# A change to a kernel

A Trainium2 kernel in Tile for eight cores. Each change is traced through the code before it is run; then its result is given, and at the end why.

## The inputs

From the reference program:

~~~python
D_MODEL = 1024
BATCH = 1
SEQ = 256
DEPTH = 2
CTX_LEN = 256
GRID_W = 64
Q_BLOCK = 128
ROPE_BASE = 10000.0
NORM_EPS = 1e-6
MLA_HEADS = 8
MLA_NOPE = 64
MLA_ROPE = 32
MLA_V = 64
Q_LORA = 256
KV_LORA = 128
MLA_WIDTH = MLA_HEADS * MLA_V
CONV_CH = 512
CONV_WIDTH = 31
DIFF_HEADS = 4
DIFF_HD = 64
DIFF_WIDTH = DIFF_HEADS * 2 * DIFF_HD
N_BRANCH = 3
IN_SPLITS = (Q_LORA, KV_LORA, MLA_ROPE, 2 * CONV_CH, DIFF_WIDTH, DIFF_WIDTH, DIFF_WIDTH, N_BRANCH * D_MODEL)
IN_COLS = Q_LORA + KV_LORA + MLA_ROPE + 2 * CONV_CH + 3 * DIFF_WIDTH + N_BRANCH * D_MODEL
N_GROUPS = 4
EXPERTS_PER_GROUP = 8
N_EXPERTS = N_GROUPS * EXPERTS_PER_GROUP
TOP_K_IN_GROUP = 2
EXPERT_FF = 256
kernel_name = 'hybrid_mla_conformer_diffattn_hmoe_block'
~~~

The reference program's inputs, by name, type and shape, before any split over the cores:

~~~text
x: bfloat16 [1, 256, 1024]
c: bfloat16 [1, 1024]
ctx: bfloat16 [1, 256, 1024]
c_ctx: bfloat16 [1024]
w_ada: bfloat16 [2, 1024, 6144]
b_ada: bfloat16 [2, 6144]
norm1_g: bfloat16 [2, 1024]
w_in: bfloat16 [2, 1024, 6048]
q_norm_g: bfloat16 [2, 256]
w_uq: bfloat16 [2, 256, 768]
kv_norm_g: bfloat16 [2, 128]
w_ukv: bfloat16 [2, 128, 1024]
conv_w: bfloat16 [2, 31, 512]
conv_b: bfloat16 [2, 512]
conv_ln_g: bfloat16 [2, 512]
conv_ln_b: bfloat16 [2, 512]
lam_q1: bfloat16 [2, 64]
lam_k1: bfloat16 [2, 64]
lam_q2: bfloat16 [2, 64]
lam_k2: bfloat16 [2, 64]
diff_subln_g: bfloat16 [2, 128]
w_o_mla: bfloat16 [2, 512, 1024]
w_o_conv: bfloat16 [2, 512, 1024]
w_o_diff: bfloat16 [2, 512, 1024]
w_out: bfloat16 [2, 1024, 1024]
norm2_g: bfloat16 [2, 1024]
w_rg: bfloat16 [2, 1024, 4]
b_rg: bfloat16 [2, 4]
w_re: bfloat16 [2, 1024, 32]
b_re: bfloat16 [2, 32]
w_gate: bfloat16 [2, 32, 1024, 256]
w_up: bfloat16 [2, 32, 1024, 256]
w_down: bfloat16 [2, 32, 256, 1024]
final_g: bfloat16 [1024]
~~~

## The kernel

This version passes the check below. Parts that the changes do not touch are left out, as marked.

~~~python
import math
import numpy as np
from concourse import mybir
import concourse.bass as bass
F32 = mybir.dt.float32
BF = mybir.dt.bfloat16
FH = mybir.dt.float16
I32 = mybir.dt.int32
ACT = mybir.ActivationFunctionType
ALU = mybir.AluOpType
AX = mybir.AxisListType
GROUPS = [list(range(8))]
EPS = 1e-6
HS = 1.0 / 16.0
BIG = 1000.0
CAP = (16, 12)
C_GLU, C_DQ, C_DK, C_DV, C_G = 416, 1440, 1952, 2464, 2976
def input_shard_spec():
    ax = ("core_a", "core_b", "hbm")
    return {
        "x": (None, ax, None),
        "ctx": (None, ax, None),
        "w_ada": (None, None, ax),
        "b_ada": (None, ax),
    }
# ... lines 26 to 29 left out
    def ang(rot):
        n = rot // 4
        inv = (np.float32(10000.0) ** (-np.arange(n, dtype=np.float32) / np.float32(n))).astype(np.float32)
        return np.concatenate([row[:, None] * inv, col[:, None] * inv], axis=-1).astype(np.float32)
# ... lines 34 to 50 left out
def kernel(tc, ins, outs):
    nc = tc.nc
    V, S, T, PL, SY = nc.vector, nc.scalar, nc.tensor, nc.gpsimd, nc.sync
# ... lines 54 to 62 left out
    with ExitStack() as st:
# ... lines 64 to 70 left out
        class _WK:
            def tile(self, shape, dt, name):
                n = int(np.prod(shape[1:])) * (4 if dt == F32 else 2)
                if n > 1024:
                    return fp_.tile(shape, dt, name=name, tag="f")
                return hp_.tile(shape, dt, name=name, tag="h")
        wk = _WK()
        def stream(shape, src, dep=None):
            t = wsp.tile(shape, BF, name="wst", tag="ws")
            after(SY.dma_start(out=t[:], in_=src), dep)
            return t
        one = st.enter_context(tc.sbuf_pool(name="one", bufs=1))
        sm = st.enter_context(tc.sbuf_pool(name="sm", bufs=2))
        psp = st.enter_context(tc.psum_pool(name="psp", bufs=4))
        psa = st.enter_context(tc.psum_pool(name="psa", bufs=2))
        def ps(shape, dt=F32, name="ps"):
            return psp.tile(shape, dt, name=name, tag="b")
        S.preload_act_table_set("natural_log_exp_and_others")
        def after(ins, dep):
            if dep is not None:
                tc.add_manual_dep(ins.ins, dep.ins.name, mybir.DependencyInfo(mybir.DependencyClass.Sync, mybir.DependencyReason.DATA), reason="paced load")
        def sigmoid(out, x):
            P = x.shape[0]
            V.tensor_scalar(out, x, -44.0, None, op0=ALU.max)
            S.activation(out, out, ACT.Exp, scale=-1.0)
            S.activation(out, out, ACT.Ln, bias=ones[0:P, 0:1])
            S.activation(out, out, ACT.Exp, scale=-1.0)
        def ordered_pe():
            return tc.manual_schedule(engines={mybir.EngineType.PE})
        def ordered():
            E = mybir.EngineType
            return tc.manual_schedule(engines={E.PE, E.DVE, E.Activation, E.Pool})
        def gather(dst, src, pattern):
            with tc.collective(replica_groups=GROUPS, shared_outs=[dst], sems=1) as cc:
                inc = cc.remote_dma_broadcast_einops(dst, src, remote_sem=cc.sems[0], repeat=pattern)
                cc.wait_inc(cc.sems[0], inc, acquire=[dst])
        def a2a(dst, src, pattern, sizes=None):
            with tc.collective(replica_groups=GROUPS, shared_outs=[dst], sems=1) as cc:
                inc = cc.remote_dma_broadcast_einops(dst, src, remote_sem=cc.sems[0], rearrange=pattern, sizes=sizes)
                cc.wait_inc(cc.sems[0], inc, acquire=[dst])
        xrow = wk.tile([64, 1024], BF, name="xrow")
        rows = cst.tile([128, 128], BF, name="rows")
        rowb = cst.tile([128, 128], BF, name="rowb")
        rows64 = cst.tile([64, 64], BF, name="rows64")
        identb = cst.tile([128, 128], BF, name="identb")
        ident = cst.tile([128, 128], F32, name="ident")
# ... lines 117 to 120 left out
        def addrows(eng, tile, key, ap, at, n, base=0):
            off[key] = base + at
            eng.dma_start(out=tile[at : at + n, :], in_=ap)
# ... lines 124 to 129 left out
        def load_ada(l, dep=None):
            wada[l] = [stream([128, 8, 256], ins["w_ada"][l][:, 256 * i : 256 * i + 256].rearrange("(k p) c -> p k c", p=128), dep) for i in range(3)]
# ... lines 132 to 135 left out
        identh = cst.tile([128, 128], FH, name="identh")
        V.tensor_copy(identh[:], identb[:])
        V.tensor_copy(ident[:], identb[:])
        ones = cst.tile([128, 128], F32, name="ones")
        V.memset(ones[:], 1.0)
        eps = cst.tile([128, 1], F32, name="eps")
        V.memset(eps[:], EPS)
        vec = cst.tile([128, 256], F32, name="vec")
        cs = cst.tile([128, 8, 2, 2], FH, name="cs")
        xT = cst.tile([128, 8, 64], F32, name="xT")
        def prologue():
# ... lines 147 to 150 left out
            cth = cst.tile([128, 16], F32, name="cth")
# ... lines 152 to 163 left out
        v64 = cst.tile([64, 64], F32, name="v64")
        nlam = cst.tile([128, 2], F32, name="nlam")
        def load_late():
            addrows(SY, rowb, "qn", ins["q_norm_g"].rearrange("l (k p) -> (l k) p", p=128), 0, 4, 128)
            addrows(SY, rowb, "kvn", ins["kv_norm_g"][:, :], 4, 2, 128)
            addrows(SY, rowb, "n2", ins["norm2_g"].rearrange("l (k p) -> (l k) p", p=128), 6, 16, 128)
            addrows(SY, rowb, "fin", ins["final_g"].rearrange("(k p) -> k p", p=128), 22, 8, 128)
            addrows(SY, rowb, "sub", ins["diff_subln_g"][:, :], 30, 2, 128)
            for i, k in enumerate(("conv_b", "conv_ln_g", "conv_ln_b")):
                SY.dma_start(out=rows64[i * 16 : (i + 1) * 16, :], in_=ins[k].rearrange("l (k p) -> (l k) p", p=64))
            for i, k in enumerate(("lam_q1", "lam_k1", "lam_q2", "lam_k2")):
                SY.dma_start(out=rows64[48 + 2 * i : 50 + 2 * i, :], in_=ins[k][:, :])
        def late_vectors():
# ... lines 177 to 182 left out
            lamp = cst.tile([64, 4], F32, name="lamp")
# ... lines 184 to 187 left out
            lame = cst.tile([128, 4], F32, name="lame")
# ... lines 189 to 192 left out
        ropet = cst.tile([112, 2, 256], F32, name="ropet")
        roped = ropet[0:64]
        ropea = ropet
        ropek = cst.tile([48, 2, 64], F32, name="ropek")
        disp = cst.tile([64, 112], F32, name="disp")
        finr = cst.tile([32, 1024], BF, name="finr")
        def load_tables(dep):
            after(SY.dma_start(out=finr[:], in_=ins["final_g"][:].unsqueeze(0).to_broadcast([32, 1024])), dep)
            after(SY.dma_start(out=roped, in_=roped_d[:, :, :]), dep)
            after(SY.dma_start(out=ropea[64:112], in_=ropea_d[:, :, :]), dep)
            after(SY.dma_start(out=disp[:], in_=disp_d[:, :]), dep)
        def rsqrt(out, ss, n):
            P = ss.shape[0]
            S.activation(out, ss, ACT.Ln, scale=1.0 / n, bias=eps[0:P])
            S.activation(out, out, ACT.Exp, scale=-0.5)
        def bc(ap, axis, shape):
            return ap.unsqueeze(axis).to_broadcast(shape)
        adai = {}
        def ada_mm(l):
            aps = ps([128, 6, 4])
            for j in range(6):
                for k in range(8):
                    T.matmul(aps[:, j, :], wada[l][j // 2][:, k, (j % 2) * 128 : (j % 2) * 128 + 128], cs[:, k, :, :], start=(k == 0), stop=(k == 7))
            return aps
        def ada_send(l, aps):
            asb = sm.tile([128, 6, 4], F32, name="asb")
            V.tensor_copy(asb[:], aps[:])
            own = sm.tile([128, 2, 6], F32, name="aown")
            for s in range(2):
                V.tensor_tensor(own[:, s, :], asb[:, :, s], asb[:, :, 2 + s], op=ALU.add)
                o = off["bada"] + l * 6
                V.tensor_tensor(own[:, s, :], own[:, s, :], vec[:, o : o + 6], op=ALU.add)
            allc = one.tile([128, 8, 12], F32, name=f"adag{l}")
            gather(allc[:], own[:].rearrange("p s j -> p (s j)"), "R p f -> S p R f")
            return allc
        def ada_recv(l, allc):
            ada = one.tile([128, 2, 48], F32, name=f"ada{l}")
# ... lines 230 to 233 left out
            def scale(nm, q, g):
                sc = one.tile([128, 2, 8], F32, name=f"sc{l}{nm}")
                gv = vec[:, off[g] + 8 * l : off[g] + 8 * l + 8]
                V.scalar_tensor_tensor(sc[:], av[:, :, q, :], 1.0, bc(gv, 1, [128, 2, 8]), op0=ALU.add, op1=ALU.mult)
                res["sc" + nm] = sc[:]
# ... lines 239 to 241 left out
            return res
        def kst(ap, ns):
            return ap[:, 0:ns, :].rearrange("p s k -> p k s").unsqueeze(3).to_broadcast([128, 8, ns, 32])
        def norm_stat(xt, n, between=lambda: None):
            sq = wk.tile([128, 8, n], F32, name="sq")
            S.activation(sq[:], xt, ACT.Square)
            between()
            sk = sm.tile([128, n], F32, name="sk")
            V.tensor_reduce(sk[:], sq[:].rearrange("p k t -> p t k"), axis=AX.X, op=ALU.add)
            sps = ps([128, n])
            T.matmul(sps[:], ones[:], sk[:], start=True, stop=True)
            r = sm.tile([128, n], F32, name="rn")
            rsqrt(r[:], sps[:], 1024)
            return r
        def norm_mod(xt, n, ns, sc, sh, r=None):
            h = wk.tile([128, 8, n], F32, name="h")
            hv = h[:].rearrange("p k (s j) -> p k s j", s=ns)
            def scaled():
                V.tensor_tensor(hv, xt.rearrange("p k (s j) -> p k s j", s=ns), kst(sc, ns), op=ALU.mult)
            if r is None:
                r = norm_stat(xt, n, scaled)
            else:
                scaled()
            V.tensor_tensor(h[:], h[:], bc(r[:], 1, [128, 8, n]), op=ALU.mult)
            V.tensor_tensor(hv, hv, kst(sh, ns), op=ALU.add)
            return h
        def split(hi, lo, src, eng=None):
            S.copy(hi, src)
            V.tensor_tensor(lo, src, hi, op=ALU.subtract)
        W = [dict(), dict()]
        krw = [cst.tile([128, 8, 48], BF, name="krw")] * 2
        uqw = [cst.tile([128, 2, 112], BF, name=f"uqw{l}") for l in range(2)]
        for t_ in krw[:1] + uqw:
            V.memset(t_[:], 0.0)
        def load_proj(l, part, dep=None):
# ... lines 277 to 279 left out
            def ld(out, in_):
                after(SY.dma_start(out=out, in_=in_), dep)
            if part == 0:
                w["s"] = wp.tile([128, 8, 416], BF, name="w_s")
# ... lines 284 to 287 left out
                cw = wp.tile([31, 128], BF, name="w_cv")
# ... lines 289 to 291 left out
            if part == 1:
                w["qk"] = wp.tile([128, 8, 128], BF, name="w_qk")
                ld(w["qk"][:, :, 0:64], kp(wi[:, bass.ds(pid * 64 + C_DQ, 64)]))
                ld(w["qk"][:, :, 64:128], kp(wi[:, bass.ds(pid * 64 + C_DK, 64)]))
                w["dv"] = wp.tile([128, 8, 128], BF, name="w_dv")
                ld(w["dv"][:], kp(wi[:, bass.ds((pid // 2) * 128 + C_DV, 128)]))
                w["glu"] = wp.tile([128, 8, 128], BF, name="w_glu")
                ld(w["glu"][:, :, 0:64], kp(wi[:, bass.ds(pid * 64 + C_GLU, 64)]))
                ld(w["glu"][:, :, 64:128], kp(wi[:, bass.ds(pid * 64 + (C_GLU + 512), 64)]))
            if part == 2:
# ... lines 302 to 305 left out
                w["ukv"] = wp.tile([128, 128], BF, name="w_ukv")
                ld(w["ukv"][:], ins["w_ukv"][l][:, bass.ds(pid * 128, 128)])
            if part == 3:
                w["gt"] = wp.tile([128, 8, 384], BF, name="w_gt")
                ld(w["gt"][:], kp(wi[:, bass.ds(pid * 384 + C_G, 384)]))
        def build_diag(l):
            w = W[l]
            cw = w["cw"]
            cps = ps([128, 32], BF)
            T.transpose(cps[:, 0:31], cw[:], identb[0:31, 0:31])
            cwt = wp.tile([128, 31], F32, name="cwt")
            V.tensor_copy(cwt[:], cps[:, 0:31])
            dg = wp.tile([128, 31, 128], BF, name="dg")
            for t in range(31):
                V.tensor_scalar(dg[:, t, :], identb[:], cwt[:, t : t + 1], None, op0=ALU.mult)
            w["dg"] = dg
        def load_o(l, lo, hi, dep=None):
            w = W[l]
            for n, k in list(enumerate(("w_o_conv", "w_o_conv", "w_o_mla", "w_o_mla", "w_o_diff", "w_o_diff")))[lo:hi]:
                for i in (n % 2,):
                    w.setdefault("o", []).append(stream([128, 2, 1024], ins[k][l][256 * i : 256 * i + 256].rearrange("(k p) c -> p k c", p=128), dep))
        def load_tail(l, dep=None):
            w = W[l]
            w["out"] = [stream([128, 2, 1024], ins["w_out"][l][256 * i : 256 * i + 256].rearrange("(k p) c -> p k c", p=128), dep) for i in range(4)]
            wr = wp.tile([128, 8, 36], BF, name="w_r")
            SY.dma_start(out=wr[:, :, 0:4], in_=ins["w_rg"][l].rearrange("(k p) c -> p k c", p=128))
            SY.dma_start(out=wr[:, :, 4:36], in_=ins["w_re"][l].rearrange("(k p) c -> p k c", p=128))
            w["r"] = wp.tile([128, 8, 36], F32, name="w_rf")
            S.copy(w["r"][:], wr[:])
            br = wp.tile([1, 36], BF, name="b_r")
            SY.dma_start(out=br[:, 0:4], in_=ins["b_rg"][l : l + 1, :])
            SY.dma_start(out=br[:, 4:36], in_=ins["b_re"][l : l + 1, :])
            w["br"] = wp.tile([1, 36], F32, name="b_rf")
            S.copy(w["br"][:], br[:])
        def load_moe(l, dep=None):
            w = W[l]
            w["g"], w["u"], w["d"] = [], [], []
            for e in range(4):
                w["g"].append(stream([128, 8, 256], ins["w_gate"][l][bass.ds(pid * 4 + e, 1)].rearrange("o (k p) c -> p (o k) c", p=128), dep))
                w["u"].append(stream([128, 8, 256], ins["w_up"][l][bass.ds(pid * 4 + e, 1)].rearrange("o (k p) c -> p (o k) c", p=128), dep))
            for e in range(4):
                w["d"].append(stream([128, 2, 1024], ins["w_down"][l][bass.ds(pid * 4 + e, 1)].rearrange("o (k p) c -> p (o k) c", p=128), dep))
        krown = cst.tile([128, 2, 4, 64], FH, name="cown0")
# ... lines 349 to 351 left out
        t2k = cst.tile([48, 64], F32, name="t2k")
        V.memset(t2k[:], 0.0)
        t2a = cst.tile([112, 256], F32, name="t2a")
        V.memset(t2a[:], 0.0)
        ovc = cst.tile([128, 128], F32, name="ovc")
        def overflow(l, ns, To, ovi, ov, h2, x1, ada):
            ovt = one.tile([128, 4096], F32, name="ovt", tag="g16")
            wb = ovt[:, 0:1536].bitcast(BF)
            zb = ovt[:, 2048:4096]
            za = [zb[0:To, 512 * q : 512 * q + 512] for q in range(2)]
            zo = zb[:, 1024 : 1024 + 8 * To].rearrange("p (k t) -> p k t", k=8)
            hh = zb[:, 1536 : 1536 + 8 * To].bitcast(FH).rearrange("p (a k t) -> p a k t", a=2, k=8)
            ho = ovc[:, 0:To]
            hs = ovc[:, 64 : 64 + To].bitcast(FH).rearrange("p (a t) -> p a t", a=2)
            _, (flag,) = nc.values_load_multi_w_load_instructions(ovi[0:1, 0:1], min_val=0, max_val=2048)
            with tc.If(flag > 0):
                split(hh[:, 0], hh[:, 1], h2[:])
                cnt = sm.tile([To, 1], F32, name="cnt")
                V.memset(cnt[:], 0.0)
                for t_ in za:
                    V.memset(t_, 0.0)
                with tc.For_i(0, 32) as i:
                    oh_ = sm.tile([To, 32], F32, name="oh_")
                    V.tensor_scalar(oh_[:], disp[0:To, 80:112], cnt[:], None, op0=ALU.is_equal)
                    V.tensor_tensor(oh_[:], oh_[:], ov[:], op=ALU.mult)
                    wc = sm.tile([To, 1], F32, name="wc")
                    V.tensor_reduce(wc[:], oh_[:], axis=AX.X, op=ALU.add)
                    V.tensor_scalar(cnt[:], cnt[:], 1.0, None, op0=ALU.add)
                    for f in range(2):
                        gu = []
                        for j, nm in enumerate(("w_gate", "w_up")):
                            wt = wb[:, 1024 * j : 1024 * j + 1024].rearrange("p (k c) -> p k c", k=8)
                            SY.dma_start(out=wt, in_=ins[nm][l][bass.ds(i, 1)][:, :, 128 * f : 128 * f + 128].rearrange("o (k p) c -> p (o k) c", p=128))
                            gu.append(wt)
                        wd = wb[:, 2048:3072]
                        SY.dma_start(out=wd, in_=ins["w_down"][l][bass.ds(i, 1)][:, 128 * f : 128 * f + 128, :].rearrange("o p c -> (o p) c"))
                        ap_ = ps([128, 2, To])
                        for j in range(2):
                            for n in range(16):
                                T.matmul(ap_[:, j, :], gu[j][:, n // 2, :], hh[:, n % 2, n // 2, :], start=(n == 0), stop=(n == 15))
                        sigmoid(ho, ap_[:, 0, :])
                        V.tensor_tensor(ho, ho, ap_[:, 0, :], op=ALU.mult)
                        V.scalar_tensor_tensor(ho, ho, HS, ap_[:, 1, :], op0=ALU.mult, op1=ALU.mult)
                        split(hs[:, 0], hs[:, 1], ho)
                        for q in range(2):
                            yp = ps([To, 512])
                            for a in range(2):
                                T.matmul(yp[:], hs[:, a, :], wd[:, 512 * q : 512 * q + 512], start=(a == 0), stop=(a == 1))
                            V.scalar_tensor_tensor(za[q], yp[:], wc[:], za[q], op0=ALU.mult, op1=ALU.add)
                zt = ps([128, 8, To])
                for k in range(8):
                    T.transpose(zt[:, k, :], za[k // 4][:, 128 * (k % 4) : 128 * (k % 4) + 128], ident[0:To, 0:To])
                V.tensor_tensor(zo.rearrange("p k (s j) -> p k s j", s=ns), zt[:].rearrange("p k (s j) -> p k s j", s=ns), kst(ada["g2"], ns), op=ALU.mult)
                V.tensor_tensor(x1[:], x1[:], zo, op=ALU.add)
        def front(xt, ada, r1):
            h = norm_mod(xt, 64, 2, ada["sc1"], ada["sh1"], r1)
            hown = wk.tile([128, 2, 8, 64], FH, name="hown")
            split(hown[:, 0], hown[:, 1], h[:])
            hG = one.tile([128, 2, 8, 8, 64], FH, name="hG", tag="g16")
            with tc.collective(replica_groups=GROUPS, shared_outs=[hG[:]], sems=2) as cc:
                incs = []
                for a in range(2):
                    incs.append(cc.remote_dma_broadcast_einops(hG[:, a].rearrange("p r k t -> p r (k t)"), hown[:, a].rearrange("p k t -> p (k t)"), remote_sem=cc.sems[a], repeat="R p f -> S p R f"))
                for a in range(2):
                    cc.wait_inc(cc.sems[a], incs[a], acquire=[hG[:, a]])
            return hown, hG
        def layer(l, xt, ada, hown, hG, after_g, after_qk, after_c, hook, hook1, hook1b, hook2):
# ... lines 419 to 428 left out
            csq = wk.tile([128, 3, 64], F32, name="csq")
# ... lines 430 to 434 left out
            rr = sm.tile([128, 128], F32, name="rr")
            rsqrt(rr[:, 0:64], ssp[:, 0, :], 256)
            rsqrt(rr[:, 64:128], ssp[:, 1, :], 128)
            cn = wk.tile([128, 4, 64], F32, name="cn")
# ... lines 439 to 449 left out
            cG = g8.tile([128, 8, 2, 4, 64], FH, name="cG", tag="g8")
# ... lines 451 to 455 left out
            def proj(out, wt, a, n):
                for k in range(8):
                    mm = T.matmul(out, wt[:, k, :], hG[:, a, :, k, 0:n], start=(a == 0 and k == 0), stop=(a == 1 and k == 7))
                return mm
            with ordered_pe():
# ... lines 461 to 466 left out
            sg = wk.tile([64, 8, To], F32, name="sg")
            sigmoid(sg[:], gps[64:128])
            uu = wk.tile([64, 8, To], F32, name="uu")
            V.tensor_tensor(uu[:], sg[:], gps[0:64], op=ALU.mult)
            after_qk(mqk)
            dq = wk.tile([64, 2, 256], F32, name="dq")
            dk = wk.tile([64, 2, 256], F32, name="dk")
            for dst, b in ((dq, 0), (dk, 64)):
                for s in range(2):
                    if s == 1 and dst is dq and l == 1:
                        continue
                    S.copy(dst[:, s, :].rearrange("p (r j) -> p r j", j=32), qkps[b : b + 64, :, 32 * s : 32 * s + 32])
                t2 = wk.tile([64, 256], F32, name="t2d")
                V.tensor_tensor(t2[32:64, :], dst[0:32, 0, :], roped[0:32, 1, :], op=ALU.mult)
# ... lines 481 to 483 left out
            dv = wk.tile([128, 4, 128], F32, name="dv")
            dvt = wk.tile([128, 2, 256], F32, name="dvt")
            for s in range(2):
                S.copy(dvt[:, s, :].rearrange("p (r j) -> p r j", j=32), dvp[:, :, 32 * s : 32 * s + 32])
            dvps = ps([128, 4, 128])
            for kt in range(4):
                T.transpose(dvps[:, kt, :], dvt[:].rearrange("p s t -> p (s t)")[:, 128 * kt : 128 * kt + 128], ident[:])
            V.tensor_copy(dv[:], dvps[:])
            qps = ps([112, 8, 64])
            for i in range(4):
                c, a = i // 2, i % 2
                mm = T.matmul(qps[:], w["uq"][:, c, :], cG[:, :, a, c, :], start=(i == 0), stop=(i == 3))
            kps = ps([128, 8, 64])
            for a in range(2):
                T.matmul(kps[:], w["ukv"][:], cG[:, :, a, 2, :], start=(a == 0), stop=(a == 1))
            if l == 0:
                after_c(mm)
            aq = wk.tile([112, 2, 256], F32, name="aq")
            ak = wk.tile([112, 2, 256], F32, name="ak")
            for s in range(ns):
                S.copy(aq[:, s, :].rearrange("p (r j) -> p r j", j=32), qps[:, :, 32 * s : 32 * s + 32])
            V.tensor_tensor(t2a[96:112, :], aq[64:80, 0, :], ropea[64:80, 1, :], op=ALU.mult)
            V.tensor_tensor(t2a[64:80, :], aq[96:112, 0, :], ropea[96:112, 1, :], op=ALU.mult)
            V.tensor_tensor(aq[64:112, 0, :], aq[64:112, 0, :], ropea[64:112, 0, :], op=ALU.mult)
            V.tensor_tensor(aq[64:112, 0, :], aq[64:112, 0, :], t2a[64:112, :], op=ALU.add)
            for s in range(2):
                S.copy(ak[0:64, s, :].rearrange("p (r j) -> p r j", j=32), kps[0:64, :, 32 * s : 32 * s + 32])
                V.tensor_tensor(ak[64:112, s, :].rearrange("p (r j) -> p r j", j=32), cG[0:48, :, 0, 3, 32 * s : 32 * s + 32], cG[0:48, :, 1, 3, 32 * s : 32 * s + 32], op=ALU.add)
            avt = wk.tile([128, 2, 256], F32, name="avt")
            for s in range(2):
                V.tensor_copy(avt[64:128, s, :].rearrange("p (r j) -> p r j", j=32), kps[64:128, :, 32 * s : 32 * s + 32])
            avps = ps([128, 4, 64])
            for kt in range(4):
                T.transpose(avps[:, kt, :], avt[64:128].rearrange("p s t -> p (s t)")[:, 128 * kt : 128 * kt + 128], ident[64:128, 64:128])
            av = wk.tile([128, 4, 64], F32, name="av")
            V.tensor_copy(av[:], avps[:])
            def scores(q, k, scale, s, i):
                k0 = 0 if s == 0 else 256
                nk = 512 - k0
                sp = psa.tile([128, 512], F32, name="sp", tag="sp")
                sc_mm[0:] = [T.matmul(sp[:, 0:nk], q[:, s, 128 * i : 128 * i + 128], k[:].rearrange("p s t -> p (s t)")[:, k0:512], start=True, stop=True)]
                mx = sm.tile([128, 1], F32, name="mx")
                V.tensor_reduce(mx[:], sp[:, 0:nk], axis=AX.X, op=ALU.max)
                V.tensor_scalar(mx[:], mx[:], -scale, None, op0=ALU.mult)
                pr = atp.tile([128, 512], F32, name="pr")
                rs = sm.tile([128, 1], F32, name="rs")
                S.activation(pr[:, 0:nk], sp[:, 0:nk], ACT.Exp, bias=mx[:], scale=scale, accum_out=rs[:])
                V.reciprocal(rs[:], rs[:])
                V.tensor_scalar(pr[:, 0:nk], pr[:, 0:nk], rs[:], None, op0=ALU.mult)
                return pr
            def mix(pr, v, d, s, i, dst):
                kts = list(range(0 if s == 0 else 2, 4))
                nn = len(kts)
                tp = psa.tile([128, 4, 128], F32, name="tp", tag="tp")
                for n in range(nn):
                    T.transpose(tp[:, n, :], pr[:, 128 * n : 128 * n + 128], ident[:])
                pt = atp.tile([128, 4, 128], F32, name="pt")
                (S.copy if i else V.tensor_copy)(pt[:, 0:nn, :], tp[:, 0:nn, :])
                op = ps([d, 128])
                for n, kt in enumerate(kts):
                    T.matmul(op[:], v[:, kt, :], pt[:, n, :], start=(n == 0), stop=(n == nn - 1))
                V.tensor_copy(dst[:, 4 * i : 4 * i + 4, 32 * s : 32 * s + 32], op[:].rearrange("p (r j) -> p r j", j=32))
            sbd = one.tile([128, 8, To], F32, name="sbd")
            sba = one.tile([64, 8, To], F32, name="sba")
            rbd = one.tile([128, 8, To], F32, name="rbd")
            rba = one.tile([64, 8, To], F32, name="rba")
            rbc = one.tile([64, 8, To], F32, name="rbc")
            def conv():
                up = one.tile([128, 2, 286], FH, name="upad")
                V.memset(up[:], 0.0)
                nt = 256 if l == 0 else 128
                if l == 0:
                    for s in range(2):
                        src = uu[:, :, 32 * s : 32 * s + 32]
                        hi = up[64 * s : 64 * s + 64, 0, 15:271].rearrange("p (r j) -> p r j", j=32)
                        lo = up[64 * s : 64 * s + 64, 1, 15:271].rearrange("p (r j) -> p r j", j=32)
                        V.tensor_copy(hi, src)
                        hi0 = hi
                        if s == 1:
                            h0 = wk.tile([64, 8, 32], FH, name="uh0")
                            V.tensor_copy(h0[:], src)
                            hi0 = h0[:]
                        V.tensor_tensor(lo, src, hi0, op=ALU.subtract)
                else:
                    uhl = wk.tile([64, 2, 256], FH, name="uhl")
                    src = uu[:, :, 0:32]
                    hi = uhl[:, 0, :].rearrange("p (r j) -> p r j", j=32)
                    lo = uhl[:, 1, :].rearrange("p (r j) -> p r j", j=32)
                    V.tensor_copy(hi, src)
                    V.tensor_tensor(lo, src, hi, op=ALU.subtract)
                    V.tensor_copy(up[0:64, :, 15:158], uhl[:, :, 0:143])
                    V.tensor_copy(up[64:128, :, 0:143], uhl[:, :, 113:256])
                vps = ps([128, 256])
                for t in range(31):
                    for a in range(2):
                        T.matmul(vps[:, 0:nt], w["dg"][:, t, :], up[:, a, t : t + nt], start=(t == 0 and a == 0), stop=(t == 30 and a == 1))
                sbc = one.tile([64, 8, To], F32, name="sbc")
                if l == 0:
                    for s in range(2):
                        S.activation(sbc[:, :, 32 * s : 32 * s + 32], vps[64 * s : 64 * s + 64, :].rearrange("p (r j) -> p r j", j=32), ACT.Copy)
                else:
                    for s in range(2):
                        S.activation(sbc[:, 4 * s : 4 * s + 4, :], vps[64 * s : 64 * s + 64, 0:128].rearrange("p (r j) -> p r j", j=32), ACT.Copy)
                a2a(rbc[:], sbc[:], "R p S f -> S p R f")
            sbg = g8.tile([128, 8, 3, To], F32, name="sbg", tag="g8")
            rbg = g8.tile([128, 8, 3, To], F32, name="rbg", tag="g8")
            def gate_chunk(c):
                gp = ps([128, 8, To])
                np_ = 2 if l == 0 else 1
                for i in range(8 * np_):
                    k, a = i // np_, i % np_
                    T.matmul(gp[:], w["gt"][:, k, 128 * c : 128 * c + 128], hG[:, a, :, k, 0:To], start=(i == 0), stop=(i == 8 * np_ - 1))
                gt = wk.tile([128, 8, To], F32, name="gt")
                V.tensor_scalar(gt[:], gp[:], -44.0, None, op0=ALU.max)
                S.activation(gt[:], gt[:], ACT.Exp, scale=-1.0)
                S.activation(gt[:], gt[:], ACT.Ln, bias=ones[:, 0:1])
                S.activation(sbg[:, :, c, :], gt[:], ACT.Exp, scale=-1.0)
            def conv_norm():
                bcv = lambda i: v64[:, 16 * i + 8 * l : 16 * i + 8 * l + 8].unsqueeze(2).to_broadcast([64, 8, To])
                cu = wk.tile([64, 8, To], F32, name="cu")
                V.tensor_tensor(cu[:], rbc[:], bcv(0), op=ALU.add)
                cq2 = wk.tile([64, 8, To], F32, name="cq2")
                S.activation(cq2[:], cu[:], ACT.Square)
                lnp = ps([64, 2, To])
                for r in range(8):
                    T.matmul(lnp[:, 0, :], ones[0:64, 0:64], cu[:, r, :], start=(r == 0), stop=(r == 7))
                for r in range(8):
                    T.matmul(lnp[:, 1, :], ones[0:64, 0:64], cq2[:, r, :], start=(r == 0), stop=(r == 7))
                mean = sm.tile([64, To], F32, name="mean")
                V.tensor_scalar(mean[:], lnp[:, 0, :], 1.0 / 512, None, op0=ALU.mult)
                m2 = sm.tile([64, To], F32, name="m2")
                V.tensor_tensor(m2[:], mean[:], mean[:], op=ALU.mult)
                var = sm.tile([64, To], F32, name="var")
                V.scalar_tensor_tensor(var[:], lnp[:, 1, :], 1.0 / 512, m2[:], op0=ALU.mult, op1=ALU.subtract)
                V.tensor_scalar(var[:], var[:], 0.0, None, op0=ALU.max)
                rl = sm.tile([64, To], F32, name="rl")
                rsqrt(rl[:], var[:], 1)
                V.tensor_tensor(cu[:], cu[:], bc(mean[:], 1, [64, 8, To]), op=ALU.subtract)
                V.tensor_tensor(cu[:], cu[:], bc(rl[:], 1, [64, 8, To]), op=ALU.mult)
                V.tensor_tensor(cu[:], cu[:], bcv(1), op=ALU.mult)
                V.tensor_tensor(cu[:], cu[:], bcv(2), op=ALU.add)
                ct = wk.tile([64, 8, To], F32, name="ct")
                sigmoid(ct[:], cu[:])
                V.tensor_tensor(ct[:], ct[:], cu[:], op=ALU.mult)
                return ct
# ... lines 629 to 637 left out
            def flush():
                (q, k, v, d, scale, s, i, dst), pr = pend.pop(0)
                mix(pr, v, d, s, i, dst)
                if s == ns - 1 and i == 1 and d == 128:
                    a2a(rbd[:], dst[:], "R p S f -> S p R f")
            ob = one.tile([128, 2, 12, To], FH, name="ob")
            def put(src, c0):
                hi0 = wk.tile([64, 8, To], FH, name="phi")
                V.tensor_copy(hi0[:], src)
                for b in range(2):
                    sv = src.rearrange("p (c b) t -> p c b t", b=2)[:, :, b, :]
                    hv = hi0[:].rearrange("p (c b) t -> p c b t", b=2)[:, :, b, :]
                    S.copy(ob[64 * b : 64 * b + 64, 0, c0 : c0 + 4, :], sv)
                    V.tensor_tensor(ob[64 * b : 64 * b + 64, 1, c0 : c0 + 4, :], sv, hv, op=ALU.subtract)
            def diff_post():
                dd = wk.tile([128, 4, To], F32, name="dd")
                rv = rbd[:].rearrange("p (h m) t -> p h m t", m=2)
                V.scalar_tensor_tensor(dd[:], rv[:, :, 1, :], nlam[:, l : l + 1], rv[:, :, 0, :], op0=ALU.mult, op1=ALU.add)
                d2 = wk.tile([128, 4, To], F32, name="d2")
# ... lines 657 to 659 left out
                rd = wk.tile([128, 4 * To], F32, name="rd")
                rsqrt(rd[:], dps[:], 128)
                sg_ = sm.tile([128, 1], F32, name="subg")
# ... lines 663 to 665 left out
            nj = len(jobs)
            g0, g1, g2 = (lambda c=c: gate_chunk(c) for c in range(3))
            norm = lambda: put(conv_norm()[:], 0)
            nop = lambda: None
            extra, then = ({2: conv, 3: g0, 5: g1, 6: g2}, {4: norm, 6: diff_post}) if l == 0 else ({1: g0, 2: g1, 3: g2}, {1: norm})
            if l == 1:
                conv()
            for n, jb in enumerate(jobs):
                q, k, v, d, scale, s, i, dst = jb
                pr = scores(q, k, scale, s, i)
                if l == 1 and n == nj - 1:
                    after_c(sc_mm[-1])
                pend.append((jb, pr))
                extra.get(n, nop)()
                if len(pend) > 1:
                    flush()
                then.get(n, nop)()
            flush()
            with tc.collective(replica_groups=GROUPS, shared_outs=[rba[:], rbg[:]], sems=2) as cc:
# ... lines 685 to 689 left out
            if l == 1:
                diff_post()
            tail_ = ordered()
            tail_.__enter__()
            yps = {}
            def branch(b):
                yps[b] = ps([128, 8, To])
                for m in range(8):
                    for i in range(8):
                        c, a = i // 2, i % 2
                        T.matmul(yps[b][:, m, :], w["o"][2 * b + c // 2][:, c % 2, 128 * m : 128 * m + 128], ob[:, a, 4 * b + c, :], start=(i == 0), stop=(i == 7))
# ... lines 701 to 705 left out
            yb = wk.tile([128, 8, To], F32, name="yb")
            yt = [wk.tile([128, 8, To], F32, name="yt") for _ in range(2)]
# ... lines 708 to 711 left out
            yh = wk.tile([128, 2, 8, To], FH, name="yh")
# ... lines 713 to 723 left out
            x1 = one.tile([128, 8, To], F32, name="x1")
            x1v = x1[:].rearrange("p k (s j) -> p k s j", s=ns)
            V.tensor_tensor(x1v, op_[:].rearrange("p k (s j) -> p k s j", s=ns), kst(ada["g1"], ns), op=ALU.mult)
            V.tensor_tensor(x1[:], x1[:], xt[:, :, 0:To], op=ALU.add)
            h2 = norm_mod(x1[:], To, ns, ada["sc2"], ada["sh2"])
            C = CAP[l]
            NA = 2 if l == 0 else 1
# ... lines 731 to 734 left out
            lg = sm.tile([To, 36], F32, name="lg")
            V.tensor_copy(lg[:], lp[:])
            hook1b()
            h2t = [wk.tile([To, 1024], FH, name=f"h2t{a}") for a in range(NA)]
# ... lines 739 to 745 left out
            gm = sm.tile([To, 1], F32, name="gm")
            V.tensor_reduce(gm[:], lg[:, 0:4], axis=AX.X, op=ALU.max)
            oh = sm.tile([To, 4], F32, name="oh")
            V.tensor_scalar(oh[:], lg[:, 0:4], gm[:], None, op0=ALU.is_ge)
            V.tensor_scalar(oh[:], oh[:], 1.0, 1.0e30, op0=ALU.subtract, op1=ALU.mult)
            em = sm.tile([To, 32], F32, name="em")
            V.tensor_tensor(em[:].rearrange("p (g e) -> p g e", g=4), lg[:, 4:36].rearrange("p (g e) -> p g e", g=4), oh[:].unsqueeze(2).to_broadcast([To, 4, 8]), op=ALU.add)
            m8 = sm.tile([To, 8], F32, name="m8")
            V.max(m8[:], em[:])
            nm1 = sm.tile([To, 1], F32, name="nm1")
            V.tensor_scalar(nm1[:], m8[:, 0:1], -1.0, None, op0=ALU.mult)
            mk = sm.tile([To, 32], F32, name="mk")
# ... lines 758 to 760 left out
            pm = sm.tile([To, 32], F32, name="pm")
            V.scalar_tensor_tensor(pm[:], mk[:], -BIG, pos[:], op0=ALU.mult, op1=ALU.add)
            G = wk.tile([To, 32, C], FH, name="G")
# ... lines 764 to 766 left out
            rx = one.tile([128, 2, 8, 4 * NA, 4 * C], FH, name="rx", tag="g16")
# ... lines 768 to 770 left out
            for hf in range(2):
                sbx = g8.tile([128, 8, 4 * NA, 4 * C], FH, name="sbx", tag="g8")
# ... lines 773 to 779 left out
            for hf in range(2):
                cc.wait_inc(cc.sems[hf], rxs[hf], acquire=[rx[:, hf]])
            rx_cc.__exit__(None, None, None)
            ngm = sm.tile([To, 1], F32, name="ngm")
            V.tensor_scalar(ngm[:], gm[:], -1.0, None, op0=ALU.mult)
            ge = sm.tile([To, 4], F32, name="ge")
            gs = sm.tile([To, 1], F32, name="gs")
            S.activation(ge[:], lg[:, 0:4], ACT.Exp, bias=ngm[:], accum_out=gs[:])
            ee = sm.tile([To, 32], F32, name="ee")
            S.activation(ee[:], em[:], ACT.Exp, bias=nm1[:])
            V.scalar_tensor_tensor(ee[:], em[:], m8[:, 1:2], ee[:], op0=ALU.is_ge, op1=ALU.mult)
            es = sm.tile([To, 1], F32, name="es")
# ... lines 792 to 794 left out
            cb = sm.tile([To, 32], F32, name="cb")
            V.tensor_scalar(cb[:], ee[:], es[:], 1.0 / HS, op0=ALU.mult, op1=ALU.mult)
            cbh = sm.tile([To, 32, 2], FH, name="cbh")
            V.tensor_copy(cbh[:, :, 0], cb[:])
            V.tensor_tensor(cbh[:, :, 1], cb[:], cbh[:, :, 0], op=ALU.subtract)
            def hidden(out, x, u):
                sigmoid(out, x)
                V.tensor_tensor(out, out, x, op=ALU.mult)
                V.scalar_tensor_tensor(out, out, HS, u, op0=ALU.mult, op1=ALU.mult)
            rby, hids, sbys, gups, pace = [], {}, {}, {}, []
            def gu_half(e, hf):
                if hf == 0:
                    gups[e] = ps([128, 4, 8 * C])
                for j in range(4):
                    wt = w["g" if j < 2 else "u"][e]
                    for i in range(4 * NA):
                        k, a = i // NA, i % NA
                        mm_ = T.matmul(gups[e][:, j, :], wt[:, 4 * hf + k, 128 * (j % 2) : 128 * (j % 2) + 128], rx[:, hf, :, i, C * e : C * e + C], start=(hf == 0 and j == 0 and i == 0), stop=(hf == 1 and j == 3 and i == 4 * NA - 1))
                return mm_
            def gate_up(e, mid=lambda: None):
                if e > 0:
                    gu_half(e, 0)
                gu_half(e, 1)
                mid()
                ap_ = gups[e]
                hid = wk.tile([128, NA, 2, 8 * C], FH, name="hid")
                hf_ = wk.tile([128, 2, 8 * C], F32, name="hf_")
                hidden(hf_[:], ap_[:, 0:2, :], ap_[:, 2:4, :])
                S.copy(hid[:, 0], hf_[:])
                if NA == 2:
                    V.tensor_tensor(hid[:, 1], hf_[:], hid[:, 0], op=ALU.subtract)
                hids[e] = hid
            def down(e):
                if e % 2 == 0:
                    sbys[e // 2] = g8.tile([8 * C, 2, NA, 1024], FH, name="sby", tag="g8")
                sby, hid = sbys[e // 2], hids[e]
                for q in range(2):
                    yp = ps([8 * C, 512])
                    for i in range(2 * NA):
                        f, a = i // NA, i % NA
                        T.matmul(yp[:], hid[:, a, f, :], w["d"][e][:, f, 512 * q : 512 * q + 512], start=(i == 0), stop=(i == 2 * NA - 1))
                    yv = sby[:, e % 2, :, 512 * q : 512 * q + 512]
                    if l == 1:
                        V.scalar_tensor_tensor(yv[:, 0], yp[:], csl[:, e : e + 1], gr[:, 512 * q : 512 * q + 512], op0=ALU.mult, op1=ALU.mult)
                    else:
                        S.activation(yv[:, 0], yp[:], ACT.Identity, scale=csl[:, e : e + 1])
                    if NA == 2:
                        V.scalar_tensor_tensor(yv[:, 1], yp[:], csl[:, e : e + 1], yv[:, 0], op0=ALU.mult, op1=ALU.subtract)
                if e % 2 == 1:
                    rb = g8.tile([8 * C, 2, NA, 1024], FH, name="rby", tag="g8")
                    a2a(rb[:].rearrange("p e a d -> p (e a d)"), sby[:].rearrange("p e a d -> p (e a d)"), "R (S c) f -> S (R c) f", {"c": C})
                    rby.append(rb)
            pace.append(gu_half(0, 0))
            csp = ps([C, 32, 2])
            for e in range(32):
                T.matmul(csp[:, e, :], G[:, e, :], cbh[:, e, :], start=True, stop=True)
            cso = sm.tile([C, 32], F32, name="cso")
            V.tensor_reduce(cso[:], csp[:], axis=AX.X, op=ALU.add)
            csl = sm.tile([8 * C, 4], F32, name="csl")
            a2a(csl[:], cso[:], "R c (S e) -> S (R c) e", {"e": 4})
            Gp = wk.tile([To, 4, 8, C], FH, name="Gp")
            V.tensor_copy(Gp[:].rearrange("p e r c -> p r e c"), G[:].rearrange("p (r e) c -> p r e c", e=4))
            gtp = ps([8 * C, 4, To], FH)
            for e in range(4):
                T.transpose(gtp[:, e, :], Gp[:, e].rearrange("p r c -> p (r c)"), identh[0:To, 0:To])
            GT = wk.tile([8 * C, 4, To], FH, name="GT")
            V.tensor_copy(GT[:], gtp[:])
            ov = sm.tile([To, 32], F32, name="ov")
            V.scalar_tensor_tensor(ov[:], pos[:], float(C), mk[:], op0=ALU.is_ge, op1=ALU.mult)
            ovn = sm.tile([To, 1], F32, name="ovn")
            V.tensor_reduce(ovn[:], ov[:], axis=AX.X, op=ALU.add)
            V.tensor_tensor(ov[:], ov[:], cb[:], op=ALU.mult)
            ovp = ps([1, 1])
            T.matmul(ovp[:], ovn[:], ones[0:To, 0:1], start=True, stop=True)
            ovi = sm.tile([1, 1], I32, name="ovi")
            V.tensor_copy(ovi[:], ovp[:])
            tail_.__exit__(None, None, None)
            if l == 1:
                with tc.manual_schedule(engines={mybir.EngineType.PE}):
                    for f_, e in ((gate_up, 0), (gate_up, 1), (gate_up, 2), (down, 0)):
                        f_(e)
                    gate_up(3, lambda: overflow(l, ns, To, ovi, ov, h2, x1, ada))
                    down(1)
                zq = [ps([32, 512]) for _ in range(2)]
                def combine(hf):
                    for q in range(2):
                        for e in range(2):
                            T.matmul(zq[q][:], GT[:, 2 * hf + e, :], rby[hf][:, e, 0, 512 * q : 512 * q + 512], start=False, stop=(hf == 1 and e == 1))
                with tc.manual_schedule(engines={mybir.EngineType.PE}):
                    for k in range(8):
                        T.matmul(zq[k // 4][:, 128 * (k % 4) : 128 * (k % 4) + 128], x1[:, k, :], ident[:], start=(k % 4 == 0), stop=False)
                    down(2)
                    down(3)
                    combine(0)
                    combine(1)
                return zq
            with tc.manual_schedule(engines={mybir.EngineType.PE}):
                for f_, e in ((gate_up, 0), (gate_up, 1), (gate_up, 2), (down, 0), (gate_up, 3), (down, 1), (down, 2), (down, 3)):
                    f_(e)
            hook2(pace)
            overflow(l, ns, To, ovi, ov, h2, x1, ada)
            zp = ps([128, 8, To])
            for hf in range(2):
                for m in range(8):
                    for i in range(2 * NA):
                        e, a = i // NA, i % NA
                        T.matmul(zp[:, m, :], rby[hf][:, e, a, 128 * m : 128 * m + 128], GT[:, 2 * hf + e, :], start=(hf == 0 and m == 0 and i == 0), stop=(hf == 1 and m == 7 and i == 2 * NA - 1))
            z = wk.tile([128, 8, To], F32, name="z")
            zv = z[:].rearrange("p k (s j) -> p k s j", s=ns)
            V.tensor_tensor(zv, zp[:].rearrange("p k (s j) -> p k s j", s=ns), kst(ada["g2"], ns), op=ALU.mult)
            x2 = one.tile([128, 8, To], F32, name=f"x2_{l}")
            V.tensor_tensor(x2[:], z[:], x1[:], op=ALU.add)
            return x2
        SY.dma_start(out=ropek[:], in_=ropek_d[bass.ds(pid, 1)].rearrange("o p a t -> (o p) a t"))
# ... lines 909 to 920 left out
        def after_c0(dep):
            load_proj(0, 3, dep)
            load_o(0, 0, 6, dep)
            load_tail(0, dep)
            load_ada(1, dep)
            load_moe(0, dep)
        M1 = 8 * CAP[1]
        gr = one.tile([M1, 1024], FH, name="gr")
        res1 = []
        def hook2(pace):
            for p in range(4):
                load_proj(1, p, pace[0])
            load_o(1, 0, 4)
            build_diag(1)
            res1.append(ada_recv(1, own1[1]))
            for q in range(2):
                tq = ps([M1, 512])
                for k in range(4):
                    T.matmul(tq[:, 128 * k : 128 * k + 128], res1[0]["g2"][:, 0, 4 * q + k : 4 * q + k + 1].to_broadcast([128, M1]), ident[:], start=True, stop=True)
                S.copy(gr[:, 512 * q : 512 * q + 512], tq[:])
# ... lines 941 to 944 left out
        def after_c1(dep):
            load_moe(1, dep)
        def after_qk1(dep):
            load_o(1, 4, 6, dep)
            load_tail(1, dep)
        zq = layer(1, x2[:], ada1, hown, hG, lambda: None, after_qk1, after_c1, lambda: None, lambda: None, lambda: None, lambda p: None)
        fs = sm.tile([32, 2], F32, name="fs")
        fo = wk.tile([32, 1024], BF, name="fo")
        for q in range(2):
            fq = wk.tile([32, 512], F32, name="fq")
            S.activation(fq[:], zq[q][:], ACT.Square, accum_out=fs[:, q : q + 1])
        r = sm.tile([32, 1], F32, name="rf")
# ... lines 957 to 961 left out
        fG = one.tile([32, 8, 1024], BF, name="fG", tag="g16")
# ... lines 963 to 965 left out
~~~

## The check

Each version is built for the chip and then run in the instruction-level simulator with its race detector on. The run must end, and the outputs must be finite and agree with the reference within bounds. A version can fail by a data race, a semaphore race, a deadlock, NaN or inf, wrong values, a read of memory that it has not written, or a refusal by the build. The simulator fills memory that was never written with NaN and refuses most reads of bytes that still belong to an earlier tile. Tile gives a tile its slot at its first write; tiles of one tag take their slots in the order in which the code first writes them, while other ready work may be reordered; a deadlock over slots is found when the kernel is built.

## Change 1, to the kernel above

~~~diff
--- before.py
+++ after.py
@@ -468,6 +468,29 @@
             sigmoid(sg[:], gps[64:128])
             uu = wk.tile([64, 8, To], F32, name="uu")
             V.tensor_tensor(uu[:], sg[:], gps[0:64], op=ALU.mult)
+            up = one.tile([128, 2, 286], FH, name="upad")
+            V.memset(up[:], 0.0)
+            if l == 0:
+                for s in range(2):
+                    src = uu[:, :, 32 * s : 32 * s + 32]
+                    hi = up[64 * s : 64 * s + 64, 0, 15:271].rearrange("p (r j) -> p r j", j=32)
+                    lo = up[64 * s : 64 * s + 64, 1, 15:271].rearrange("p (r j) -> p r j", j=32)
+                    S.copy(hi, src)
+                    hi0 = hi
+                    if s == 1:
+                        h0 = wk.tile([64, 8, 32], FH, name="uh0")
+                        V.tensor_copy(h0[:], src)
+                        hi0 = h0[:]
+                    V.tensor_tensor(lo, src, hi0, op=ALU.subtract)
+            else:
+                uhl = wk.tile([64, 2, 256], FH, name="uhl")
+                src = uu[:, :, 0:32]
+                hi = uhl[:, 0, :].rearrange("p (r j) -> p r j", j=32)
+                lo = uhl[:, 1, :].rearrange("p (r j) -> p r j", j=32)
+                S.copy(hi, src)
+                V.tensor_tensor(lo, src, hi, op=ALU.subtract)
+                S.copy(up[0:64, :, 15:158], uhl[:, :, 0:143])
+                S.copy(up[64:128, :, 0:143], uhl[:, :, 113:256])
             after_qk(mqk)
             dq = wk.tile([64, 2, 256], F32, name="dq")
             dk = wk.tile([64, 2, 256], F32, name="dk")
@@ -511,7 +534,7 @@
                 V.tensor_tensor(ak[64:112, s, :].rearrange("p (r j) -> p r j", j=32), cG[0:48, :, 0, 3, 32 * s : 32 * s + 32], cG[0:48, :, 1, 3, 32 * s : 32 * s + 32], op=ALU.add)
             avt = wk.tile([128, 2, 256], F32, name="avt")
             for s in range(2):
-                V.tensor_copy(avt[64:128, s, :].rearrange("p (r j) -> p r j", j=32), kps[64:128, :, 32 * s : 32 * s + 32])
+                S.copy(avt[64:128, s, :].rearrange("p (r j) -> p r j", j=32), kps[64:128, :, 32 * s : 32 * s + 32])
             avps = ps([128, 4, 64])
             for kt in range(4):
                 T.transpose(avps[:, kt, :], avt[64:128].rearrange("p s t -> p (s t)")[:, 128 * kt : 128 * kt + 128], ident[64:128, 64:128])
@@ -549,30 +572,7 @@
             rba = one.tile([64, 8, To], F32, name="rba")
             rbc = one.tile([64, 8, To], F32, name="rbc")
             def conv():
-                up = one.tile([128, 2, 286], FH, name="upad")
-                V.memset(up[:], 0.0)
                 nt = 256 if l == 0 else 128
-                if l == 0:
-                    for s in range(2):
-                        src = uu[:, :, 32 * s : 32 * s + 32]
-                        hi = up[64 * s : 64 * s + 64, 0, 15:271].rearrange("p (r j) -> p r j", j=32)
-                        lo = up[64 * s : 64 * s + 64, 1, 15:271].rearrange("p (r j) -> p r j", j=32)
-                        V.tensor_copy(hi, src)
-                        hi0 = hi
-                        if s == 1:
-                            h0 = wk.tile([64, 8, 32], FH, name="uh0")
-                            V.tensor_copy(h0[:], src)
-                            hi0 = h0[:]
-                        V.tensor_tensor(lo, src, hi0, op=ALU.subtract)
-                else:
-                    uhl = wk.tile([64, 2, 256], FH, name="uhl")
-                    src = uu[:, :, 0:32]
-                    hi = uhl[:, 0, :].rearrange("p (r j) -> p r j", j=32)
-                    lo = uhl[:, 1, :].rearrange("p (r j) -> p r j", j=32)
-                    V.tensor_copy(hi, src)
-                    V.tensor_tensor(lo, src, hi, op=ALU.subtract)
-                    V.tensor_copy(up[0:64, :, 15:158], uhl[:, :, 0:143])
-                    V.tensor_copy(up[64:128, :, 0:143], uhl[:, :, 113:256])
                 vps = ps([128, 256])
                 for t in range(31):
                     for a in range(2):
@@ -667,7 +667,7 @@
             g0, g1, g2 = (lambda c=c: gate_chunk(c) for c in range(3))
             norm = lambda: put(conv_norm()[:], 0)
             nop = lambda: None
-            extra, then = ({2: conv, 3: g0, 5: g1, 6: g2}, {4: norm, 6: diff_post}) if l == 0 else ({1: g0, 2: g1, 3: g2}, {1: norm})
+            extra, then = ({2: conv, 3: g0, 5: g1, 6: g2}, {4: norm, 6: diff_post}) if l == 0 else ({1: g0, 2: g1, 3: g2}, {2: norm})
             if l == 1:
                 conv()
             for n, jb in enumerate(jobs):
@@ -811,11 +811,10 @@
                         k, a = i // NA, i % NA
                         mm_ = T.matmul(gups[e][:, j, :], wt[:, 4 * hf + k, 128 * (j % 2) : 128 * (j % 2) + 128], rx[:, hf, :, i, C * e : C * e + C], start=(hf == 0 and j == 0 and i == 0), stop=(hf == 1 and j == 3 and i == 4 * NA - 1))
                 return mm_
-            def gate_up(e, mid=lambda: None):
+            def gate_up(e):
                 if e > 0:
                     gu_half(e, 0)
                 gu_half(e, 1)
-                mid()
                 ap_ = gups[e]
                 hid = wk.tile([128, NA, 2, 8 * C], FH, name="hid")
                 hf_ = wk.tile([128, 2, 8 * C], F32, name="hf_")
@@ -871,21 +870,18 @@
             tail_.__exit__(None, None, None)
             if l == 1:
                 with tc.manual_schedule(engines={mybir.EngineType.PE}):
-                    for f_, e in ((gate_up, 0), (gate_up, 1), (gate_up, 2), (down, 0)):
+                    for f_, e in ((gate_up, 0), (gate_up, 1), (gate_up, 2), (down, 0), (gate_up, 3), (down, 1), (down, 2), (down, 3)):
                         f_(e)
-                    gate_up(3, lambda: overflow(l, ns, To, ovi, ov, h2, x1, ada))
-                    down(1)
-                zq = [ps([32, 512]) for _ in range(2)]
+                zq = [psa.tile([32, 512], F32, name="zq", tag="sp") for _ in range(2)]
                 def combine(hf):
                     for q in range(2):
                         for e in range(2):
-                            T.matmul(zq[q][:], GT[:, 2 * hf + e, :], rby[hf][:, e, 0, 512 * q : 512 * q + 512], start=False, stop=(hf == 1 and e == 1))
+                            T.matmul(zq[q][:], GT[:, 2 * hf + e, :], rby[hf][:, e, 0, 512 * q : 512 * q + 512], start=(hf == 0 and e == 0), stop=(hf == 1 and e == 1))
                 with tc.manual_schedule(engines={mybir.EngineType.PE}):
+                    combine(0)
+                    overflow(l, ns, To, ovi, ov, h2, x1, ada)
                     for k in range(8):
-                        T.matmul(zq[k // 4][:, 128 * (k % 4) : 128 * (k % 4) + 128], x1[:, k, :], ident[:], start=(k % 4 == 0), stop=False)
-                    down(2)
-                    down(3)
-                    combine(0)
+                        T.matmul(zq[k // 4][:, 128 * (k % 4) : 128 * (k % 4) + 128], x1[:, k, :], ident[:], start=False, stop=False)
                     combine(1)
                 return zq
             with tc.manual_schedule(engines={mybir.EngineType.PE}):
~~~

### Trace

1. The diff, hunk by hunk.
 - (a) The building of `up` (tag `upad`, pool `one`) moves from `conv()` to just after `uu`. Casts and copies move from VectorE to ScalarE. `uh0` and `uhl` (tag "h") move with it.
 - (b) The `avt` copies out of `kps` move to ScalarE.
 - (c) `conv()` keeps only the matmuls, the `sbc` copies and the `a2a`.
 - (d) At l == 1, `norm` runs after job 2, not job 1.
 - (e) `gate_up` loses `mid`.
 - (f) At l == 1, all gate_up/down calls come first and `zq` moves to `psa` tag "sp". `combine(0)` now starts the group, then `overflow`, the x1 matmuls and `combine(1)` follow.

2. Hunk (a), names. `conv` never assigns `up`, so it reads the enclosing layer's `up`, bound before either call: l == 1 calls it before the job loop, l == 0 at job 2. The new layer-scope `s`, `src`, `hi`, `lo` meet printed loops that bind their own `s`, and `put` has its own parameter `src`. `uu` is written one line earlier.

3. Hunk (a), bytes, l == 0.
 - `V.memset(up[:], 0.0)` covers all 2 × 286 columns. For s = 0, `S.copy(hi, src)` writes partitions 0-63, columns 15..270 of plane 0; VectorE then reads `hi` and writes plane 1. For s = 1 the output is partitions 64-127 and `hi0` is `h0`, at partitions 0-63.
 - So the subtract's two SBUF inputs both start in quadrant 0, away from the hang that the Trainium skill describes for inputs in different quadrants.
 - Does ScalarE's fp16 rounding differ from the VectorE cast in `h0`? `put` pairs the same two casts, `S.copy(ob[...], sv)` with `V.tensor_copy(hi0[:], src)`. Even a last-bit difference would cost only fp16 rounding, within the scale of other fp16 data here.
 - Tap t reads `up[:, a, t : t + 256]`: t = 0 takes 0..255, t = 15 takes 15..270, t = 30 takes 30..285. All are written.

4. Hunk (a), l == 1. `hi` and `lo` fill 8 × 32 = 256 columns of both `uhl` planes. `up[0:64, :, 15:158]` takes 0..142 and `up[64:128, :, 0:143]` takes 113..255, 143 columns each. These are the removed slices, and the memset supplies the rest. With nt = 128, t = 30 ends at column 157, in bounds. ScalarE writes SBUF, and an output at 64 from an input at 0 is the form `put` already uses.

5. Ordering for (a). The writers are now on two engines, memset on VectorE and copies on ScalarE. Can the zeroing land after the data? Both touch the same tile, so Tile records the write-after-write and emits the wait; nothing here sits in `tile_critical`. Layer 1's `up` needs layer 0's slot, free once layer 0's conv matmuls finish, and those do not depend on layer 1. `uu` is released earlier than before.

6. Hunk (b). `kps[64:128]` is fp32 PSUM, which ScalarE may read; output and input both start at 64. All of `avt[64:128]`, both s, is filled before the transposes. Tile serialises this with the other `kps` readers by bank.

7. Hunks (c) and (d). `conv` keeps its place, so the `rbc` exchange is still issued before `norm`. The printed extras reach n = 3, so key 2 exists. At n = 2, `g1` runs, then `flush` (with a possible `rbd` exchange), then `norm`. `norm` issues no collective and writes `ob` columns 0..3, which are read only in `branch`, later. `lnp` takes one "b" slot, transiently.

8. Hunk (f), slots. "sp" has two slots of one bank ([128,512] fp32 = 2 KiB); `zq` is two tiles of 2 KiB per partition. The `sp` score tiles were last read by the Exp in `scores`, long before, so both slots come free, and nothing printed later asks for "sp". "b" keeps all four slots for `overflow`'s `ap_`, `yp` and `zt`, so pressure there falls.

9. Hunk (f), accumulation.
 - For q = 0, hf = 0, e = 0: start=True over all 512 columns, 32 partitions. By the Trainium skill this clears the bank's bits in the written quadrant (0-31), then overwrites and sets them. e = 1 adds.
 - The x1 matmuls k = 0..3 add into columns 0-127, 128-255, 256-383, 384-511 of `zq[0]`, k = 4..7 likewise in `zq[1]`, all start=False. `combine(1)` adds, with stop at e = 1.
 - Does any second start clear a partial sum? None: the former `k % 4 == 0` is now False, and each `zq` owns its bank. Other groups opened in between, in `overflow`, are in "b" banks. Sum: 4 experts + x1, as before.

10. Is x1 complete when read? `overflow` ends with `V.tensor_tensor(x1[:], x1[:], zo, op=ALU.add)`, and the x1 matmuls come after it in the code, so the dependency holds; `combine(0)` reads no x1. `ovt` (tag g16, one slot) needs `rx` released: its last reader is `gu_half(3, 1)`, earlier on PE.

11. Deadlock over `h2`. At l == 1 it is 8 × 32 × 4 = 1024 bytes, tag "h", and is now held past hid 3, because `overflow` reads it after `down(3)`.
 - The count of "h" slots is left out, so the minimum is compared. Before, reaching `overflow` needed `down(0)`: h2, GT, hf_, hid, at least four slots.
 - Now, with four: hid 0 goes at `down(0)`; hid 1 takes its slot and goes at `down(1)`; hid 2 at `down(2)`; then hid 3. PE order gate_up 0,1,2, down 0, gate_up 3, down 1, 2, 3 allows each release. PSUM meanwhile holds at most three `gups`, and each `yp` fits in what is left of the four "b" slots. The minimum does not rise.

12. Deadlock over exchanges. `combine(0)` waits for `rby[0]`, sent after `down(1)`, which precedes it on every core's PE order. `overflow` contains no collective, so cores with different flags do not diverge in exchanges. `rby[1]` is sent after `down(3)`, also earlier; `combine(1)` alone waits for it. The g8 sequence sby, rby, sby, rby is unchanged.

13. Hunk (e). The only caller that passed `mid` is rewritten; the layer 0 calls pass only `e`.

14. Weighing. No fault was found. The riskiest new access is the start=False x1 accumulation into `zq`, closed by `start=(hf == 0 and e == 0)` over the full bank width in `combine(0)`. Next is `h2` living longer in "h", whose slot count is left out. The forecast is a pass.

Verdict before the run: it passes the check (chance of passing: 86 in 100).

### Result

The version passed the check.

## Why change 1 passed

A near version deadlocked:

~~~text
concourse.bass_interp.DeadlockException: Deadlock detected!
Tile ps_3686 (needed by I-3658, BassTileConditionalBlock from kernel.py::367) is waiting for a slot of tag 'b' of pool 'psp' (bufs=4); only 2 of that tag's slots are held (by ps_3635, ps_3636), but this control-flow block can't start until as many are free as its body uses.
If the tiles on a line above must be live at the same time, raise bufs= for their tag or give some of them another tag.
Core 0, ins I-3798, InstMatmult from kernel.py::884 deadlocked waiting for instruction I-3797, InstTensorTensor from kernel.py::405 to complete in instruction I-3798
[cut]
~~~

From that version to this one:

~~~diff
--- before.py
+++ after.py
@@ -873,5 +873,5 @@
                     for f_, e in ((gate_up, 0), (gate_up, 1), (gate_up, 2), (down, 0), (gate_up, 3), (down, 1), (down, 2), (down, 3)):
                         f_(e)
-                zq = [ps([32, 512]) for _ in range(2)]
+                zq = [psa.tile([32, 512], F32, name="zq", tag="sp") for _ in range(2)]
                 def combine(hf):
                     for q in range(2):
~~~

The change fills `zq` before the conditional block. `combine(0)` now writes both tiles ahead of `overflow`, and the x1 matmuls and `combine(1)` still have to write them after it. The two slots therefore stay held across `with tc.If(flag > 0)`, whose body takes tag "b" tiles (`ap_`, `yp`, `zt`).

The rule, from the message: the block cannot start until as many slots are free as its body uses. In the near version `zq` came from `ps`, tag "b" with bufs=4; ps_3635 and ps_3636, likely the two `zq`, held two, and two free were too few. The block waited for those slots. I-3798, an InstMatmult and likely the first x1 matmul, waited for I-3797, the tensor_tensor likely ending `overflow`. The slots could only be freed after those matmuls: a cycle.

`psa.tile([32, 512], F32, name="zq", tag="sp")` breaks it. Tag "sp" has two slots, one bank each; its score tiles are finished by then, and the block takes none of it. All four "b" slots can drain for the body.

The earlier kernel also drew `zq` from `ps`, but `overflow` ran inside `gate_up(3)`, before the first write of `zq`, so `zq` held no slot at the block.

The trace in hindsight. The forecast was right. Step 8 decided it: `zq` sits in "sp" and "b" stays whole for `ap_`, `yp` and `zt`. It did not state the rule in the message, that the block waits for all its body's slots at once, and step 14 ranked the start=False accumulation as riskiest instead; the near version failed on slots. The pass settles, for the simulator, the accumulation of step 9 and shows that any rounding difference in step 3 stays within the bounds. Step 11 rested on the unprinted count of "h" slots, and step 7 on the partly printed job list; the pass closes both doubts. The chip itself was not run.

To carry over. When an accumulator is opened before a Tile conditional block and finished after it, count the slots of its tag that it holds across the block against those the block's body needs, since the block waits for all of them at once.
